# A change to a kernel

A Trainium2 kernel in Tile. Each change is traced through the code before it is run; then its result is given, and at the end why.

## The inputs

From the reference program:

~~~python
D_MODEL = 1024
BATCH = 1
SEQ = 256
DEPTH = 2
CHUNK = 64
N_MEM = 256
ROPE_THETA = 10000.0
LN_EPS = 1e-5
POOL_GROUPS = 4
POOL_GROUP_DIM = 128
POOL_WINDOWS = (2, 4, 8, 16)
POOL_WIDTH = POOL_GROUPS * POOL_GROUP_DIM
ATT_HEADS = 8
ATT_HEAD_DIM = 64
ATT_WIDTH = ATT_HEADS * ATT_HEAD_DIM
IDX_HEADS = 8
IDX_HEAD_DIM = 64
TOPK_MAX = 256
Q_BLOCK = 128
MEM_HEADS = 4
MEM_HEAD_DIM = 128
MEM_WIDTH = MEM_HEADS * MEM_HEAD_DIM
N_BRANCH = 3
BRANCH_WIDTH = 512
IN_WIDTHS = (POOL_WIDTH, ATT_WIDTH, ATT_WIDTH, ATT_WIDTH, IDX_HEADS * IDX_HEAD_DIM,
             IDX_HEAD_DIM, IDX_HEADS, MEM_WIDTH, N_BRANCH * D_MODEL)
D_IN = sum(IN_WIDTHS)
N_EXPERTS = 16
N_GROUPS = 4
EXPERTS_PER_GROUP = N_EXPERTS // N_GROUPS
TOP_K_EXPERTS = 2
GROUP_SCORE_TOPK = 2
D_EXPERT = 512
MOE_BLOCK = 128
DN_ALPHA = (2 * DEPTH) ** 0.25
DN_BETA = (8 * DEPTH) ** -0.25
kernel_name = 'hybrid_pool_dsa_mem_moe_deepnorm'
_drawn_inputs = setup_inputs
def setup_inputs(seed: int = 0) -> dict:
    key = jax.random.key(seed)
    ks = jax.random.split(key, 20)
    f32 = jnp.float32
    nrm = lambda k, shape, scale: jax.random.normal(k, shape, f32) * scale
    return {
        'x': nrm(ks[0], (BATCH, SEQ, D_MODEL), 1.0),
        'mem': nrm(ks[1], (BATCH, N_MEM, D_MODEL), 1.0),
        'positions': jnp.broadcast_to(jnp.arange(SEQ, dtype=jnp.int32)[None], (BATCH, SEQ)),
        'w_in': nrm(ks[2], (DEPTH, D_MODEL, D_IN), D_MODEL ** -0.5),
        'b_in': nrm(ks[3], (DEPTH, D_IN), 0.02),
        'pool_w': nrm(ks[4], (DEPTH, POOL_GROUPS, POOL_GROUP_DIM, POOL_GROUP_DIM), POOL_GROUP_DIM ** -0.5),
        'pool_scale': 1.0 + nrm(ks[5], (DEPTH, POOL_WIDTH), 0.02),
        'w_mem_kv': nrm(ks[6], (DEPTH, D_MODEL, 2 * MEM_WIDTH), D_MODEL ** -0.5),
        'w_br': nrm(ks[7], (DEPTH, N_BRANCH, BRANCH_WIDTH, D_MODEL), DN_BETA * BRANCH_WIDTH ** -0.5),
        'w_out': nrm(ks[8], (DEPTH, D_MODEL, D_MODEL), DN_BETA * D_MODEL ** -0.5),
        'ln1_g': 1.0 + nrm(ks[9], (DEPTH, D_MODEL), 0.02),
        'ln1_b': nrm(ks[10], (DEPTH, D_MODEL), 0.02),
        'w_router': nrm(ks[11], (D_MODEL, N_EXPERTS), D_MODEL ** -0.5),
        'router_bias': nrm(ks[12], (N_EXPERTS,), 0.01),
        'w1': nrm(ks[13], (DEPTH, N_EXPERTS, D_MODEL, D_EXPERT), D_MODEL ** -0.5),
        'w3': nrm(ks[14], (DEPTH, N_EXPERTS, D_MODEL, D_EXPERT), D_MODEL ** -0.5),
        'w2': nrm(ks[15], (DEPTH, N_EXPERTS, D_EXPERT, D_MODEL), DN_BETA * D_EXPERT ** -0.5),
        'ln2_g': 1.0 + nrm(ks[16], (DEPTH, D_MODEL), 0.02),
        'ln2_b': nrm(ks[17], (DEPTH, D_MODEL), 0.02),
    }
def setup_inputs(seed=0):
    import zlib
    import numpy as np
    out = dict(_drawn_inputs(seed))
    spreads = {}
    factors = {'b_in': 3.962, 'pool_scale': 6.046}
    for name, (base, spread) in spreads.items():
        noise = np.random.default_rng([zlib.crc32(name.encode()), seed]).standard_normal(out[name].shape)
        drawn = base * np.exp(spread * noise) if base else spread * noise
        out[name] = __import__('jax').numpy.asarray(drawn.astype(out[name].dtype))
    for name, factor in factors.items():
        out[name] = (out[name] * factor).astype(out[name].dtype)
    return out
~~~

## The kernel

This version passes the check below. Parts that the changes do not touch are left out, as marked.

~~~python
import math
from contextlib import ExitStack
import numpy as np
import concourse.bacc as _bacc
import concourse.bass as bass
import concourse.tile as tile
from concourse import mybir
from concourse.bass_utils import run_bass_kernel_spmd
F32 = mybir.dt.float32
F32R = mybir.dt.float32r
BF = mybir.dt.bfloat16
I32 = mybir.dt.int32
U32 = mybir.dt.uint32
AF = mybir.ActivationFunctionType
OP = mybir.AluOpType
AX = mybir.AxisListType
PSUM = bass.MemoryType.PSUM
D = 1024
T = 256
NL = 2
NE = 16
CAP = 64
ALPHA = float((2 * NL) ** 0.25)
EPS = 1e-5
WINDOWS = (2, 4, 8, 16)
LOOK = 2
BUDGET = (1.8, 1.3)
CREDIT = 2
DELAY = {}
HOOK = None
POOL_EVERY = 3
C_ID, C_RK, C_FIX, C_I4, C_SGN, C_INVF, C_TRI, C_N = 0, 128, 192, 256, 260, 261, 262, 390
P_BC, P_PS, P_LN, P_RB, P_WR, P_N = 0, 90, 98, 162, 178, 306
B_IQ, B_Q, B_K, B_MQ, B_U, B_G, B_IKW, NB = 0, 4, 8, 12, 16, 20, 44, 45
def body(tc, out, xT, xtok, memT, pos, cst, par, pw, vb, lnr, wi, wik, wm, wb, wo, w1, w3, w2):
    nc = tc.nc
    ctx = ExitStack()
    V, S, G = nc.vector, nc.scalar, nc.gpsimd
    ctx.enter_context(tc.manual_schedule())
    cp = ctx.enter_context(tc.tile_pool(name="cp", bufs=1))
    slots = ctx.enter_context(tc.tile_pool(name="slots", bufs=1))
    spl = ctx.enter_context(tc.tile_pool(name="spl", bufs=3))
    sm = ctx.enter_context(tc.tile_pool(name="sm", bufs=2))
    ps = ctx.enter_context(tc.tile_pool(name="ps", bufs=2, space=PSUM))
    def pj(name):
        return ps.tile([128, 512], F32, name=name, tag="pj", bufs=2)
    def at(name):
        return ps.tile([128, 512], F32, name=name, tag="at", bufs=4)
    def tr(name):
        return ps.tile([128, 512], F32, name=name, tag="tr", bufs=2)
    NH = 18
    fl_ = [f"H{i}" for i in range(NH)]
    held = {}
    stream = []
    live = {}
    nxt = [0]
    limit = [0]
    def take(name, shape, dt=F32):
        assert fl_, (name, sorted(held))
        h = fl_.pop(0)
        held[name] = h
        return slots.tile(shape, dt, name=name, tag=h)
    def pump():
        while nxt[0] < len(stream) and fl_ and len(live) < limit[0]:
            key, shape, src = stream[nxt[0]]
            t = take("ck_" + "_".join(map(str, key)), shape)
            nc.sync.dma_start(t, src)
            live[key] = t
            nxt[0] += 1
    def free(*names):
        for n in names:
            fl_.append(held.pop(n))
        pump()
    def ring(n):
        limit[0] = n
        pump()
    def get(*key):
        return live[key]
    def done(*key):
        live.pop(key)
        free("ck_" + "_".join(map(str, key)))
    def plan(l):
        def add(key, src, c):
            stream.append(((l,) + key, [128, src.shape[-1] // c, c], src.rearrange("p (k c) -> p k c", c=c)))
        pos_ = {"iq": 0, "q": 1, "k": 2, "v": 3, "mq": 4, "u": 5}
        order = ("iq", "ikw", "mk", "mv", "q", "k", "v", "u", "mq") if l == 0 else (
            "mk", "mv", "iq", "ikw", "q", "k", "v", "u", "mq")
        for nm in order:
# ... lines 89 to 109 left out
    C = cp.tile([128, C_N], F32, name="C")
    P = cp.tile([128, P_N], F32, name="P")
    xt = cp.tile([128, 2, D], F32, name="xt")
    ident = C[:, C_ID:C_ID + 128]
    wr = P[:, P_WR:P_WR + 128].rearrange("p (k e) -> p k e", e=16)
    tri = cp.tile([128, 128], BF, name="tri")
    ones = cp.tile([128, 128], BF, name="ones")
    onef = cp.tile([1, 128], F32, name="onef")
    half = cp.tile([128, 2], F32, name="half")
    gs8 = cp.tile([128, 2, 8], F32, name="gs8")
    cosT = cp.tile([128, T], F32, name="cosT")
    sinT = cp.tile([128, T], F32, name="sinT")
    def bc1(a, n):
        return a.rearrange("p (o k) -> p o k", o=1).broadcast_to([128, n, a.shape[-1]])
    def bcl(a, n):
        return a.rearrange("p (k o) -> p k o", o=1).broadcast_to([128, a.shape[-1], n])
    def bias(l, b):
        return P[:, P_BC + l * NB + b:P_BC + l * NB + b + 1]
    def ln_col(l, w, k):
        o = P_LN + (l * 4 + w) * 8 + k
        return P[:, o:o + 1]
# ... lines 131 to 133 left out
    chains = []
    flags = {}
    def tick():
        now[0] += 1
        for i in range(2):
            credit[i] = min(credit[i] + BUDGET[i], CREDIT * BUDGET[i])
        run_chains()
    def run_chains(all_=False):
        moved = True
        while moved and (min(credit) > 0 or all_):
            moved = False
            for ch in list(chains):
                if ch[1] is not None and not ch[1]():
                    continue
                ch[1] = None
                lab = (ch[2], ch[3])
                if lab in DELAY and lab not in waited and not all_:
                    waited.add(lab)
                    ch[1] = after(DELAY[lab])
                    moved = True
                    break
                label[0] = lab
                ch[3] += 1
                try:
                    r = next(ch[0])
                except StopIteration:
                    label[0] = None
                    chains.remove(ch)
                    moved = True
                    break
                label[0] = None
                if callable(r):
                    ch[1] = r
                else:
                    credit[0] -= r[0]
                    credit[1] -= r[1]
                moved = True
                break
    label = [None]
    waited = set()
    PE = HOOK(nc.tensor, label) if HOOK else nc.tensor
    def chain(g, name):
        chains.append([g, None, name, 0])
    def flag(*names):
        return lambda: all(n in flags for n in names)
    def after(n):
        t = now[0] + n
        return lambda: now[0] >= t
    deferred = []
    def run_deferred():
        while deferred:
            deferred.pop(0)()
    def unit(view, a, b, fn):
        queue.append((split(view, a, b), fn))
        run_deferred()
        if len(queue) > LOOK:
            step()
    def step():
        (h, lo), fn = queue.pop(0)
        fn(h, lo)
        tick()
    def flush():
        while queue:
            run_deferred()
            step()
        run_deferred()
    def settle():
        stuck = 0
        while chains and stuck < 64:
            n = now[0]
            k = [(len(chains), tuple(c[3] for c in chains))]
            run_chains(True)
            stuck = stuck + 1 if k[0] == (len(chains), tuple(c[3] for c in chains)) else 0
            now[0] += 1
        if chains:
            finish()
    def finish():
        flush()
        while chains:
            n = len(chains)
            run_chains(True)
            now[0] += 1
    def split_x(raw, nm):
        hi = take(nm + "_h", [128, 8, 256], F32R)
        lo = take(nm + "_l", [128, 8, 256], F32R)
        for q in range(4):
            qs = slice(2 * q, 2 * q + 2)
            S.copy(hi[:, qs], raw[:, qs])
            V.tensor_tensor(lo[:, qs], raw[:, qs], hi[:, qs].bitcast(F32), op=OP.subtract)
        return hi, lo
    nsplit = [0]
    def split(view, a, b):
        t = spl.tile([128, 2, 1024], F32R, name="wsp", tag="sp")
        hi = t[:, 0, 0:a * b].rearrange("p (a b) -> p a b", b=b)
        lo = t[:, 1, 0:a * b].rearrange("p (a b) -> p a b", b=b)
        S.copy(hi, view)
        nsplit[0] += 1
        (G if nsplit[0] % POOL_EVERY == 0 else V).tensor_tensor(lo, view, hi.bitcast(F32), op=OP.subtract)
        return hi, lo
    def mm3(p, ah, al, bh, bl, first, last):
        PE.matmul(p, ah, bh, start=first, stop=False)
        PE.matmul(p, ah, bl, start=False, stop=False)
        PE.matmul(p, al, bh, start=False, stop=last)
    def unit_cm(l, nm, i, c, x, evac, m=128, last=False):
        ck = get(l, nm, i)
        def fn(h, lo):
            p = pj(nm)[0:m, 0:256]
            for k in range(8):
                mm3(p, h[:, k], lo[:, k], x[0][:, k], x[1][:, k], k == 0, k == 7)
            evac(p)
        unit(ck[:, :, c * m:(c + 1) * m], 8, m, fn)
        if last:
            done(l, nm, i)
    def units_cm4(l, nm, x, evac):
        for i in range(2):
            for c in range(2):
                def ev(p, b=2 * i + c):
                    evac(b, p)
                    if b == 3:
                        flags[nm] = 1
                unit_cm(l, nm, i, c, x, ev, last=c == 1)
    def units_tm(l, nm, x, evac):
        for hf in range(2):
            ck = get(l, nm, hf)
            box = []
            for u in range(2):
                def fn(h, lo, u=u, hf=hf, box=box):
                    if u == 0:
                        box.extend((at if hf else pj)(nm) for _ in range(2))
                    for i in range(2):
                        for kk in range(4):
                            k = 4 * u + kk
                            xs = slice(i * 128, (i + 1) * 128)
                            mm3(box[i][:, 0:256], x[0][:, k, xs], x[1][:, k, xs], h[:, kk], lo[:, kk], k == 0, k == 7)
                    if u == 1:
                        for i in range(2):
                            evac(i, hf, box[i][:, 0:256])
                        if hf == 1:
                            flags[nm] = 1
                unit(ck[:, 4 * u:4 * u + 4, :], 4, 256, fn)
            done(l, nm, hf)
    def swaps(s, t):
        for a, b in ((0, 32), (32, 0), (64, 96), (96, 64)):
            if a < 64:
                S.copy(s[a:a + 32], t[b:b + 32])
            else:
                V.tensor_copy(s[a:a + 32], t[b:b + 32])
                yield 0.6, 0.9
    def rotate(t, s, nb):
        G.tensor_tensor(s, s, bc1(sinT, nb), op=OP.mult)
        V.tensor_tensor(t, t, bc1(cosT, nb), op=OP.mult)
        yield 0.3 * nb, 0
        yield after(1)
        V.tensor_tensor(t, t, s, op=OP.add)
        yield 0.3 * nb, 0
    def rstd_of(mv):
        ve = sm.tile([128, 2], F32, name="ve", tag="ve")
        y = sm.tile([128, 2], F32, name="yn", tag="yn")
        z = sm.tile([128, 2], F32, name="zn", tag="zn")
        V.tensor_scalar(ve, mv[:, :, 1], EPS, None, op0=OP.add)
        G.tensor_tensor(y, ve, half[:, 0:2], op=OP.pow)
        V.tensor_tensor(z, y, y, op=OP.mult)
        V.tensor_tensor(z, z, ve, op=OP.mult)
        V.tensor_scalar(z, z, -0.5, 1.5, op0=OP.mult, op1=OP.add)
        V.tensor_tensor(y, y, z, op=OP.mult)
        return y
    def load_gb(l, w):
        gb = take("gb", [128, 2, D])
        o = (l * 4 + w) * D
        nc.gpsimd.dma_start(gb, bass.AP(tensor=lnr.tensor, offset=lnr.offset + o, ap=[[0, 128], [D, 2], [1, D]]))
        return gb
    def affine_pool(gb):
        for i in range(2):
            G.tensor_tensor(xt[:, i], xt[:, i], gb[:, 0], op=OP.mult)
            G.tensor_tensor(xt[:, i], xt[:, i], gb[:, 1], op=OP.add)
        free("gb")
    def row_pairs(nm, lhs, rhs, i):
        K = 128 * (i + 1)
        done_ = {}
        def box(h):
            if h % 4 == 0:
                for d in range(2):
                    done_[h + d] = at(nm).rearrange("p (a k) -> p a k", k=256)
                for hh in range(h, h + 4):
                    r = slice((hh % 2) * 64, (hh % 2) * 64 + 64)
                    PE.matmul(done_[h + hh % 2][:, (hh - h) // 2, 0:K], lhs[r, hh // 2, i * 128:(i + 1) * 128], rhs(r, hh),
                              start=True, stop=True)
            return done_[h]
        return box
    def rope_tables(posi):
        ang = sm.tile([128, T], F32, name="ang", tag="e0")
# ... lines 325 to 334 left out
        n = sm.tile([128, T], F32, name="n", tag="e2")
# ... lines 336 to 348 left out
        V.tensor_scalar(n, n, lim, -lim, op0=OP.min, op1=OP.max)
        V.tensor_scalar(sinT, sinT, rc[:, 0:1], None, op0=OP.mult)
        S.activation(cosT, n, AF.Sin)
        flags["rope"] = 1
        yield 1.6, 0.8
    posi = sm.tile([128, T], I32, name="posi", tag="e1")
    nc.sync.dma_start(posi, bass.AP(tensor=pos.tensor, offset=pos.offset, ap=[[0, 128], [1, T]]))
    rc = cp.tile([128, 2], F32, name="rc")
    nc.sync.dma_start(rc, cst[:, C_SGN:C_SGN + 2])
    xraw = take("xraw", [128, 8, 256])
    xv = xT.rearrange("p (k t) -> p k t", t=T)
    for hf in range(2):
        nc.sync.dma_start(xraw[:, 4 * hf:4 * hf + 4], xv[:, 4 * hf:4 * hf + 4])
    ring(1)
    nc.sync.dma_start(P, par)
    ring(2)
    nc.sync.dma_start(C, cst)
    ring(3)
    memraw = take("memraw", [128, 8, 256])
    nc.sync.dma_start(memraw, memT.rearrange("p (k t) -> p k t", t=T))
    ring(8)
    G.memset(ones, 1.0)
    G.memset(onef, 1.0)
    G.memset(half, -0.5)
    G.memset(gs8, -3.0e38)
    list(rope_tables(posi))
    X = {"x": split_x(xraw, "x")}
    free("xraw")
    def tables():
        yield after(3)
        V.tensor_copy(tri, C[:, C_TRI:C_TRI + 128])
        nc.gpsimd.dma_start(xt, xtok.rearrange("p (i d) -> p i d", d=D))
    chain(tables(), "tab")
    for l in range(NL):
        E = {"mem": mem_hl} if l else {}
        def mem_units():
            mem = E["mem"]
            mkv = take("mkv", [128, 2, 4, 256])
            E["mkv"] = mkv
            units_cm4(l, "mk", mem, lambda c, p: S.copy(mkv[:, 0, c], p))
            mvv = mkv[:, 1].rearrange("p (i a) t -> p i (a t)", i=2)
            units_tm(l, "mv", mem, lambda i, hf, p: S.copy(mvv[:, i, hf * 256:(hf + 1) * 256], p))
        if l:
            mem_units()
            finish()
            flags.clear()
            flags["mk"] = flags["mv"] = flags["rope"] = 1
            free("mem_h", "mem_l")
        x = X["x"]
        ring(9)
        vbt = sm.tile([128, 512], F32, name="vbt", tag="vp", bufs=1)
        nc.gpsimd.dma_start(vbt, bass.AP(tensor=vb.tensor, offset=vb.offset + l * 512, ap=[[0, 128], [1, 512]]))
        iqs = take("iqs", [128, 2, 4, 256])
        us = take("us", [128, 2, 4, 256])
        iq, u = iqs[:, 0], us[:, 0]
        ikw = sm.tile([72, 256], F32, name="ikw", tag="e0")
        ikt = sm.tile([128, 2, 256], F32, name="ikt", tag="ikt", bufs=1)
        iw = sm.tile([128, 2, 8], F32, name="iw", tag="iw", bufs=1)
        bmask = [sm.tile([128, 256], F32, name="sc", tag=f"sc{i}", bufs=1) for i in range(2)]
        def c_index():
            yield flag("iq")
            yield from swaps(iqs[:, 1], iq)
            yield flag("ikw", "rope")
            for a in (0, 64):
                V.tensor_copy(ikt[a:a + 64, 0], ikw[0:64])
                V.tensor_copy(ikt[a:a + 32, 1], ikw[32:64])
                V.tensor_copy(ikt[a + 32:a + 64, 1], ikw[0:32])
            yield after(1)
            p = tr("iwt")
            for i in range(2):
                PE.transpose(p[:, i * 8:(i + 1) * 8], ikw[64:72, i * 128:(i + 1) * 128], ident[64:72, 64:72])
            V.tensor_scalar(iw, p[:, 0:16].rearrange("p (i h) -> p i h", h=8), 8.0 ** -0.5, 0.125,
                            op0=OP.mult, op1=OP.mult)
            yield after(1)
            yield from rotate(iq, iqs[:, 1], 4)
            yield after(1)
            yield from rotate(ikt[:, 0:1], ikt[:, 1:2], 1)
            ik = ikt[:, 0]
            yield after(1)
            for i in range(2):
                K = 128 * (i + 1)
                sc = bmask[i]
                box = row_pairs("idx", iq, lambda r, hh: ik[r, 0:K], i)
                for h in (0, 1, 4, 5):
                    p = box(h)
                    rel = sm.tile([128, 2, 256], F32, name="rel", tag="a2", bufs=4)
                    S.activation(rel[:, :, 0:K], p[:, :, 0:K], AF.Relu)
                    yield 0, 0.3 * (i + 1)
                    for a in range(2):
                        hh = h + 2 * a
                        if hh == 0:
                            V.tensor_scalar(sc[:, 0:K], rel[:, a, 0:K], iw[:, i, hh:hh + 1], None, op0=OP.mult)
                        else:
                            V.scalar_tensor_tensor(sc[:, 0:K], rel[:, a, 0:K], iw[:, i, hh:hh + 1], sc[:, 0:K],
                                                   op0=OP.mult, op1=OP.add)
                    yield 0.4 * (i + 1), 0
                V.memset(sc[0:64, K - 64:K], -3.0e38)
                for r in range(8):
                    m8 = sm.tile([128, 8], F32, name="m8", tag="m8")
                    V.max(m8, sc[:, 0:K])
                    V.match_replace(sc[:, 0:K], m8, sc[:, 0:K], -3.3e38)
                    yield 0.4 * (i + 1), 0
                V.tensor_scalar(sc[:, 0:K], sc[:, 0:K], float(np.float32(-3.3e38)), -1.0e30,
                                op0=OP.not_equal, op1=OP.mult)
            flags["idx"] = 1
        def c_rot():
            yield flag("q")
            if l == 0:
                free("mem_h", "mem_l")
            yield from swaps(us[:, 1], q)
            yield flag("k")
            yield from rotate(q, us[:, 1], 4)
            yield from swaps(us[:, 1], k_)
            yield after(2)
            yield from rotate(k_, us[:, 1], 4)
            yield after(1)
            flags["rot"] = 1
        def c_att():
# ... lines 467 to 469 left out
            for i in range(2):
                K = 128 * (i + 1)
                nk = i + 1
                mx = sm.tile([128, 8], F32, name="mx", tag="mx")
                nm = sm.tile([128, 8], F32, name="nm", tag="nm")
                su = sm.tile([128, 8], F32, name="su", tag="su")
# ... lines 476 to 519 left out
        def c_mem():
# ... lines 521 to 529 left out
            for i in range(2):
                ts_ = slice(i * 128, (i + 1) * 128)
                mx = sm.tile([128, 4], F32, name="mmx", tag="mmx")
                nm = sm.tile([128, 4], F32, name="mnm", tag="mnm")
                su = sm.tile([128, 4], F32, name="msu", tag="msu")
                for h2 in range(2):
                    p = at("ms").rearrange("p (a k) -> p a k", k=256)
                    for a in range(2):
                        h = 2 * h2 + a
                        PE.matmul(p[:, a], mq[:, h, ts_], mk[:, h], start=True, stop=True)
                    hs = slice(2 * h2, 2 * h2 + 2)
                    V.tensor_reduce(mx[:, hs], p, axis=AX.X, op=OP.max)
                    V.tensor_scalar(nm[:, hs], mx[:, hs], -msc, None, op0=OP.mult)
                    for a in range(2):
                        h = 2 * h2 + a
# ... lines 545 to 548 left out
                for h in range(4):
                    V.tensor_scalar(pp[:, h], pp[:, h], su[:, h:h + 1], None, op0=OP.mult)
                yield 0.9, 0
                yield after(2)
                for h in range(0, 4, 2):
                    p = tr("mtr")
# ... lines 555 to 559 left out
                    yield 0, 0.5
                yield after(1)
                for h in range(4):
                    p = tr("mav")
                    for b in range(2):
                        PE.matmul(p[:, 0:128], mvv[:, b, h * 128:(h + 1) * 128], pTv[:, h, b], start=b == 0, stop=b == 1)
                    S.copy(memo[:, 0, h, ts_], p[:, 0:128])
                    V.tensor_tensor(memo[:, 1, h, ts_], p[:, 0:128], memo[:, 0, h, ts_].bitcast(F32), op=OP.subtract)
                    yield 0.2, 0.2
            free("mp", "mkv", "vm")
            flags["memo"] = 1
        def c_pool():
            yield flag("u")
            pwt = sm.tile([128, 4, 128], F32, name="pwt", tag="vp", bufs=1)
            nc.gpsimd.dma_start(pwt, pw[l].rearrange("p (g e) -> p g e", e=128))
            pl = take("pl", [128, 2, 4, 256], F32R)
            E["pl"] = pl
            pab = take("pab", [128, 2, 4, 256])
            cur = u
            for g in range(4):
                dst = pab[:, g % 2]
                w = WINDOWS[g] // 2
                V.tensor_copy(dst[:, g:4, 0:w], cur[:, g:4, 0:w])
                V.tensor_tensor(dst[:, g:4, w:T], cur[:, g:4, w:T], cur[:, g:4, 0:T - w], op=OP.add)
                yield 0.3 * (4 - g), 0
                cur = dst
            for g in range(4):
                a = pab[:, g % 2, g]
                V.tensor_tensor(a[:, 0:16], a[:, 0:16], C[:, C_FIX + 16 * g:C_FIX + 16 * g + 16], op=OP.mult)
                V.scalar_tensor_tensor(u[:, g], a, 1.0 / WINDOWS[g], u[:, g], op0=OP.mult, op1=OP.subtract)
                yield 0.5, 0
            yield after(1)
            for g in range(4):
                a = pab[:, g % 2, g]
                p = tr("pm")[:, 0:256]
                PE.matmul(p, pwt[:, g], u[:, g], start=True, stop=True)
                o = P_PS + l * 4 + g
                V.tensor_scalar(a, p, P[:, o:o + 1], None, op0=OP.mult)
                S.copy(pl[:, 0, g], a)
                V.tensor_tensor(pl[:, 1, g], a, pl[:, 0, g].bitcast(F32), op=OP.subtract)
                yield 1.0, 0.3
            free("us", "pab")
            flags["pl"] = 1
        for nm, g in (("idx", c_index()), ("rot", c_rot()), ("att", c_att()), ("mem", c_mem()), ("pool", c_pool())):
            chain(g, nm + str(l))
        def ev_bias(t, b0):
            return lambda c, p: S.activation(t[:, c], p, AF.Identity, bias=bias(l, b0 + c))
        units_cm4(l, "iq", x, ev_bias(iq, B_IQ))
        def ev(p):
            S.activation(ikw, p, AF.Identity, bias=bias(l, B_IKW)[0:72])
            flags["ikw"] = 1
# ... lines 611 to 619 left out
        units_cm4(l, "q", x, ev_bias(q, B_Q))
        ring(3)
        units_cm4(l, "k", x, ev_bias(k_, B_K))
        units_tm(l, "v", x, lambda i, hf, p: V.tensor_tensor(
            vv[:, i, hf * 256:(hf + 1) * 256], p, vbt[:, hf * 256:(hf + 1) * 256], op=OP.add))
        E["dsa"] = take("dsa", [128, 2, 4, 256], F32R)
        E["pp"] = take("pp", [128, 8, 256])
        E["pT"] = take("pT", [128, 2048])
        units_cm4(l, "u", x, ev_bias(u, B_U))
        units_cm4(l, "mq", x, ev_bias(mq, B_MQ))
        gt = {}
        def c_sig():
            yield flag("att", "memo")
            for b in range(0, 24, 4):
                yield lambda: "raw" + str(b + 3) in flags or "sig" in flags
                n = len([c for c in range(b, b + 4) if "raw" + str(c) in flags])
                if n:
                    t = gt[b // 8][:, b % 8:b % 8 + n]
                    S.activation(t, t, AF.Sigmoid)
                    yield 0, 0.3 * n
                if n < 4:
                    break
        chain(c_sig(), f"sig{l}")
        for gi in range(12):
            n = gi // 4
            if gi % 4 == 0:
                gt[n] = take(f"g{n}", [128, 8, 256])
            for c in range(2):
                def ev(p, b=2 * gi + c):
                    raw = "att" not in flags or "memo" not in flags
                    S.activation(gt[b // 8][:, b % 8], p, AF.Identity if raw else AF.Sigmoid, bias=bias(l, B_G + b))
                    flags["raw" + str(b) if raw else "sig"] = 1
                unit_cm(l, "g", gi, c, x, ev, last=c == 1)
        settle()
        mg = []
        def begin_wb():
            free("x_h", "x_l")
            mg.extend(take("mg_" + a, [128, 8, 256], F32R) for a in "hl")
            ring(9)
            return load_gb(l, 0)
        brs = (E["pl"], E["dsa"], E["memo"])
        for c in range(8):
            ck = get(l, "wb", c)
            box = {}
            def wb_mm(h, lo, n, k0):
                p = (pj("wb") if n < 2 else tr("wb"))[:, 0:256]
                for k in range(4):
                    mm3(p, h[:, k0 + k], lo[:, k0 + k], brs[n][:, 0, k], brs[n][:, 1, k], k == 0, k == 3)
                return p
            def fa(h, lo, c=c, box=box):
                if c == 0:
                    E["gb"] = begin_wb()
                m = sm.tile([128, 256], F32, name="m", tag="e0")
                m2 = sm.tile([128, 256], F32, name="m2", tag="e2")
                box["m"], box["m2"] = m, m2
                p = wb_mm(h, lo, 0, 0)
                V.tensor_tensor(m, p, gt[0][:, c], op=OP.mult)
                p = wb_mm(h, lo, 1, 4)
                V.tensor_tensor(m2, p, gt[1][:, c], op=OP.mult)
                (V if c == 7 else G).tensor_tensor(m, m, m2, op=OP.add)
            def fb(h, lo, c=c, box=box):
                m = box["m"]
                m3 = sm.tile([128, 256], F32, name="m3", tag="e1")
                p = wb_mm(h, lo, 2, 0)
                V.tensor_tensor(m3, p, gt[2][:, c], op=OP.mult)
                V.tensor_tensor(m, m, m3, op=OP.add)
                def fin():
                    S.copy(mg[0][:, c], m)
                    V.tensor_tensor(mg[1][:, c], m, mg[0][:, c].bitcast(F32), op=OP.subtract)
                deferred.append(fin)
# ... lines 690 to 692 left out
        st = sm.tile([128, 2, 4, 6], F32, name="st", tag="st")
        po = {}
        for g, kq in ((0, 0), (1, 0), (0, 1), (1, 1), (2, 0), (2, 1), (3, 0), (3, 1)):
            ck = get(l, "wo", g)
            def fo(h, lo, g=g, kq=kq):
# ... lines 698 to 705 left out
                if kq == 1:
                    for i in range(2):
                        xs = xt[:, i, g * 256:(g + 1) * 256]
                        V.scalar_tensor_tensor(xs, xs, ALPHA, po[g][i][:, 0:256], op0=OP.mult, op1=OP.add)
                        V.bn_stats(st[:, i, g], xs)
            unit(ck[:, 4 * kq:4 * kq + 4], 4, 256, fo)
            if kq == 1:
                done(l, "wo", g)
        flush()
        free("g0", "g1", "g2", "dsa", "memo", "pl")
        ring(13)
        free("mg_h", "mg_l")
        mv = sm.tile([128, 2, 2], F32, name="mvar", tag="mvar")
        for i in range(2):
            V.bn_aggr(mv[:, i], st[:, i])
        y = rstd_of(mv)
        nh = [take("nh_h", [128, 2, D], F32R), take("nh_l", [128, 2, D], F32R)]
        for i in range(2):
            V.tensor_scalar(xt[:, i], xt[:, i], mv[:, i, 0:1], y[:, i:i + 1], op0=OP.subtract, op1=OP.mult)
        wrg = sm.tile([128, 8, 16], F32, name="wrg", tag="wrg", bufs=1)
        crow = sm.tile([1, 16], F32, name="crow", tag="crow", bufs=1)
# ... lines 727 to 731 left out
        V.tensor_copy(crow, p[0:1, 0:16])
        nT = take("nT", [128, 8, 256])
        for k2 in range(4):
            p = tr("xtr") if k2 % 2 == 0 else pj("xtr")
            for i in range(2):
                for kk in range(2):
                    k = 2 * k2 + kk
                    PE.transpose(p[:, kk * 256 + i * 128:kk * 256 + (i + 1) * 128],
                                 xt[:, i, k * 128:(k + 1) * 128], ident)
            dst = nT[:, 2 * k2:2 * k2 + 2].rearrange("p k t -> p (k t)")
            if k2 % 2 == 0:
                S.copy(dst, p)
            else:
                V.tensor_copy(dst, p)
        for i in range(2):
            S.copy(nh[0][:, i], xt[:, i])
        lg = tr("rt")
        for i in range(2):
# ... lines 750 to 754 left out
        def rt(shape, name, dt=F32):
            return sm.tile(shape, dt, name=name, tag="r_" + name, bufs=1)
# ... lines 757 to 807 left out
        PT, PQ = {}, {}
        def onehot(qd):
            Pq = sm.tile([128, 2, 256], F32R, name="Pq", tag="a2", bufs=4)
            PQ[qd] = Pq
            for i in range(2):
                V.tensor_tensor(Pq[:, i].rearrange("p (e r) -> p e r", r=64), bc1(C[:, C_RK:C_RK + 64], 4),
                                bcl(rkm[:, i, 4 * qd:4 * qd + 4], 64), op=OP.is_equal)
        def gather(qd):
            Pq = PQ[qd]
            for c in range(8):
                o = (tr("gx") if c % 2 == 0 else pj("gx"))[:, 0:256]
                for i in range(2):
                    for hl in range(2):
                        PE.matmul(o, nh[hl][:, i, c * 128:(c + 1) * 128], Pq[:, i],
                                  start=i == 0 and hl == 0, stop=i == 1 and hl == 1)
                if c % 2 == 0:
                    S.activation(xg[:, c], o, AF.Identity, bias=ln_col(l, 1, c), scale=ln_col(l, 0, c))
                else:
                    V.tensor_scalar(xg[:, c], o, ln_col(l, 0, c), ln_col(l, 1, c), op0=OP.mult, op1=OP.add)
        def gates_moe():
            tmp = rt([128, 2, 16], "tmp")
            V.tensor_tensor(tmp, mb, sco, op=OP.mult)
            ws = rt([128, 2], "ws")
            V.tensor_reduce(ws, tmp, axis=AX.X, op=OP.add)
            V.reciprocal(ws, ws)
            V.tensor_tensor(Gt, tmp, bcl(ws, 16), op=OP.mult)
            V.scalar_tensor_tensor(Go, rkv[:, 0:2], float(CAP), Gt, op0=OP.is_ge, op1=OP.mult)
            cm = rt([128, 1], "cm")
            V.tensor_reduce(cm, rkv[:, 2], axis=AX.X, op=OP.max)
            V.tensor_scalar(fl, cm[0:1], float(CAP), None, op0=OP.is_gt)
        def placement(qd):
            Pq = PQ.pop(qd)
# ... lines 840 to 850 left out
                for i in range(2):
                    PE.transpose(p[:, jj * 256 + i * 128:jj * 256 + (i + 1) * 128],
                                 Pq[:, i, jj * 128:(jj + 1) * 128].bitcast(F32), ident)
            t = sm.tile([128, 2, 256], F32R, name="PT", tag="a2", bufs=4)
            V.tensor_copy(t, p.rearrange("p (j t) -> p j t", t=256))
            PT[qd] = t
        def overflow():
            v_ = nc.values_load(fl[0:1, 0:1], min_val=0, max_val=1)
            with tc.If(v_ > 0):
                xo = spl.tile([128, 8, 256], F32, name="xo", tag="sp")
                for k in range(8):
                    p = tr("oxt")
                    for i in range(2):
                        PE.matmul(p[:, i * 128:(i + 1) * 128], nh[0][:, i, k * 128:(k + 1) * 128].bitcast(F32),
                                  ident, start=True, stop=False)
                        PE.matmul(p[:, i * 128:(i + 1) * 128], nh[1][:, i, k * 128:(k + 1) * 128].bitcast(F32),
                                  ident, start=False, stop=True)
                    V.tensor_scalar(xo[:, k], p[:, 0:256], ln_col(l, 0, k), ln_col(l, 1, k), op0=OP.mult, op1=OP.add)
                for e in range(NE):
                    yo = [at("yo") for _ in range(4)]
                    for f in range(4):
                        wt = spl.tile([128, 2, 8, 128], F32, name="wt", tag="sp")
                        fs = slice(f * 128, (f + 1) * 128)
                        nc.sync.dma_start(wt[:, 0], w1[l, e].rearrange("p (k c) -> p k c", c=512)[:, :, fs])
                        nc.sync.dma_start(wt[:, 1], w3[l, e].rearrange("p (k c) -> p k c", c=512)[:, :, fs])
                        w2t = spl.tile([128, 2048], F32, name="w2t", tag="sp")
                        nc.sync.dma_start(w2t[:, 0:1024], w2[l, e].rearrange("p (k c) -> p k c", c=1024)[:, f])
                        ph = [pj("oh1"), pj("oh3")]
                        for w in range(2):
                            for k in range(8):
                                PE.matmul(ph[w][:, 0:256], wt[:, w, k], xo[:, k], start=k == 0, stop=k == 7)
                        ht = w2t[:, 1024:1280]
                        S.activation(ht, ph[0][:, 0:256], AF.Silu)
                        V.tensor_tensor(ht, ht, ph[1][:, 0:256], op=OP.mult)
                        for i in range(2):
                            for hf in range(2):
                                PE.matmul(yo[2 * i + hf], ht[:, i * 128:(i + 1) * 128], w2t[:, hf * 512:(hf + 1) * 512],
                                          start=f == 0, stop=f == 3)
                    for i in range(2):
                        for hf in range(2):
                            xs = xt[:, i, hf * 512:(hf + 1) * 512]
                            V.scalar_tensor_tensor(xs, yo[2 * i + hf], Go[:, i, e:e + 1], xs, op0=OP.mult, op1=OP.add)
        st2 = sm.tile([128, 2, 2, 6], F32, name="st2", tag="st")
        def combine(j, yt, stats=False):
            for i in range(2):
                for hf in range(2):
                    p = tr("cb")
                    for hl in range(2):
                        PE.matmul(p, PT[j // 2][:, j % 2, i * 128:(i + 1) * 128], yt[:, hl, hf], start=hl == 0, stop=hl == 1)
                    xs = xt[:, i, hf * 512:(hf + 1) * 512]
                    if j == 0:
                        V.scalar_tensor_tensor(xs, xs, ALPHA, p, op0=OP.mult, op1=OP.add)
                    else:
                        V.tensor_tensor(xs, xs, p, op=OP.add)
                    if stats:
                        V.bn_stats(st2[:, i, hf], xs)
        onehot(0)
        gather(0)
        affine_pool(E["gb"])
        ring(15)
        gates_moe()
        onehot(1)
        prev = None
        for j in range(NE // 2):
            qd, jj = j // 2, j % 2
            if j == NE // 2 - 1 and l + 1 < NL:
                mem_hl = split_x(get(l + 1, "memraw", 0), "mem")
                done(l + 1, "memraw", 0)
                ring(8)
            if j == NE // 2 - 2:
                free("nh_h", "nh_l")
            if j == 1:
                combine(*prev)
                prev = None
                overflow()
            eA, eB = 2 * j, 2 * j + 1
            hp = {}
            hs = spl.tile([128, 4, 512], F32, name="hs", tag="sp")
            for nm in ("w1", "w3"):
                p = at("h" + nm)
                for hh in range(2):
                    for kk in range(4):
                        k = 4 * hh + kk
                        for a, e in ((0, eA), (1, eB)):
                            o = jj * 128 + a * 64
                            PE.matmul(p[a * 64:(a + 1) * 64], xg[:, k, o:o + 64], get(l, nm, e, hh)[:, kk],
                                      start=k == 0, stop=k == 7)
# ... lines 938 to 940 left out
                if nm == "w1":
                    S.activation(hs[:, 0], p, AF.Silu)
            V.tensor_tensor(hs[:, 1], hs[:, 0], hp["w3"], op=OP.mult)
            if jj == 0:
                placement(qd)
            if prev is not None:
                combine(*prev)
            if jj == 1 and qd < 3:
                gather(qd + 1)
                if qd < 2:
                    onehot(qd + 2)
            if j == NE // 2 - 1:
                free("xg")
            p = tr("ht")
            for f in range(4):
                PE.transpose(p[:, f * 128:(f + 1) * 128], hs[:, 1, f * 128:(f + 1) * 128], ident)
            S.copy(hs[:, 2], p)
            hT = hs[:, 2].rearrange("p (f s) -> p f s", s=128)
            yp = [pj("y"), pj("y")]
            for f in range(4):
                for hf in range(2):
                    for a, e in ((0, eA), (1, eB)):
                        PE.matmul(yp[hf][a * 64:(a + 1) * 64], hT[:, f, a * 64:(a + 1) * 64],
                                  get(l, "w2", e, f // 2)[:, f % 2, hf * 512:(hf + 1) * 512], start=f == 0, stop=f == 3)
                if f % 2 == 1:
                    done(l, "w2", eA, f // 2)
                    done(l, "w2", eB, f // 2)
            yt = spl.tile([128, 2, 2, 512], F32R, name="yt", tag="sp")
            for hf in range(2):
                S.activation(yt[:, 0, hf], yp[hf], AF.Copy, scale=gsl[:, j:j + 1])
                V.scalar_tensor_tensor(yt[:, 1, hf], yp[hf], gsl[:, j:j + 1], yt[:, 0, hf].bitcast(F32),
                                       op0=OP.mult, op1=OP.subtract)
            prev = (j, yt)
        if l + 1 == NL:
            gb = load_gb(l, 2)
        last_yt = prev[1]
        def tail_stats():
            combine(NE // 2 - 1, last_yt, True)
            mv2 = sm.tile([128, 2, 2], F32, name="mvar2", tag="mvar")
            for i in range(2):
                V.bn_aggr(mv2[:, i], st2[:, i])
            return mv2
        if l + 1 < NL:
            def next_x(l=l):
                mv2 = tail_stats()
                gb = load_gb(l, 2)
                yield 4.8, 0
                y2 = rstd_of(mv2)
                for i in range(2):
                    V.tensor_scalar(xt[:, i], xt[:, i], mv2[:, i, 0:1], y2[:, i:i + 1], op0=OP.subtract, op1=OP.mult)
                yield 2.6, 0
                xr = take("xraw", [128, 8, 256])
                hi = take("x_h", [128, 8, 256], F32R)
                lo = take("x_l", [128, 8, 256], F32R)
                for k in range(8):
                    p, o = tr("xtr"), 0
                    for i in range(2):
                        PE.transpose(p[:, o + i * 128:o + (i + 1) * 128], xt[:, i, k * 128:(k + 1) * 128], ident)
                    if k % 2 == 0:
                        S.activation(xr[:, k], p[:, o:o + 256], AF.Identity, bias=ln_col(l, 3, k), scale=ln_col(l, 2, k))
                    else:
                        V.tensor_scalar(xr[:, k], p[:, o:o + 256], ln_col(l, 2, k), ln_col(l, 3, k), op0=OP.mult, op1=OP.add)
                        qs = slice(k - 1, k + 1)
                        S.copy(hi[:, qs], xr[:, qs])
                        V.tensor_tensor(lo[:, qs], xr[:, qs], hi[:, qs].bitcast(F32), op=OP.subtract)
                        yield 0.9, 0.9
                X["x"] = (hi, lo)
                free("xraw")
                affine_pool(gb)
            chain(next_x(), "nx")
        else:
            mv2 = tail_stats()
            y2 = rstd_of(mv2)
            for i in range(2):
                for hf in range(2):
                    xs = xt[:, i, hf * 512:(hf + 1) * 512]
                    V.scalar_tensor_tensor(xs, xs, mv2[:, i, 0:1], gb[:, 0, hf * 512:(hf + 1) * 512], op0=OP.subtract, op1=OP.mult)
                    V.scalar_tensor_tensor(xs, xs, y2[:, i:i + 1], gb[:, 1, hf * 512:(hf + 1) * 512], op0=OP.mult, op1=OP.add)
                    nc.sync.dma_start(out[0, i * 128:(i + 1) * 128, hf * 512:(hf + 1) * 512], xs)
    ctx.close()
def constants():
    c = np.zeros((128, C_N), np.float32)
# ... lines 1023 to 1031 left out
    c[:, C_INVF] = inv[p % 32]
    c[:, C_TRI:C_TRI + 128] = p[:, None] < p[None, :]
    return c
def kmajor(w):
    return np.ascontiguousarray(w.reshape(-1, 128, w.shape[-1]).transpose(1, 0, 2)).reshape(128, -1)
def kernel(x, mem, positions, w_in, b_in, pool_w, pool_scale, w_mem_kv, w_br, w_out, ln1_g, ln1_b,
           w_router, router_bias, w1, w3, w2, ln2_g, ln2_b):
    A = lambda a: np.asarray(a)
    x, mem, w_in, b_in = A(x), A(mem), A(w_in), A(b_in)
    w_mem_kv, w_br, w_out, w1, w3, w2 = A(w_mem_kv), A(w_br), A(w_out), A(w1), A(w3), A(w2)
    segs = {"iq": 2048, "q": 512, "k": 1024, "v": 1536, "mq": 2632, "u": 0}
    starts = [segs[n] + 256 * i for n in ("iq", "q", "k", "v", "mq", "u") for i in range(2)]
# ... lines 1044 to 1076 left out
    aps = {n: nc.dram_tensor(n, a.shape, mybir.dt.from_np(a.dtype), kind="ExternalInput").ap() for n, a in arr.items()}
    o = nc.dram_tensor("out_0_dram", (1, T, D), F32, kind="ExternalOutput").ap()
# ... lines 1079 to 1083 left out
~~~

## The check

Each version is built for the chip and then run in the instruction-level simulator with its race detector on. The run must end, and the outputs must be finite and agree with the reference within bounds. A version can fail by a data race, a semaphore race, a deadlock, NaN or inf, wrong values, a read of memory that it has not written, or a refusal by the build. The simulator fills memory that was never written with NaN and refuses most reads of bytes that still belong to an earlier tile. Tile gives a tile its slot at its first write; tiles of one tag take their slots in the order in which the code first writes them, while other ready work may be reordered; a deadlock over slots is found when the kernel is built.

## Change 1, to the kernel above

~~~diff
--- before.py
+++ after.py
@@ -39,7 +39,7 @@
     ctx.enter_context(tc.manual_schedule())
     cp = ctx.enter_context(tc.tile_pool(name="cp", bufs=1))
     slots = ctx.enter_context(tc.tile_pool(name="slots", bufs=1))
-    spl = ctx.enter_context(tc.tile_pool(name="spl", bufs=3))
+    spl = ctx.enter_context(tc.tile_pool(name="spl", bufs=1))
     sm = ctx.enter_context(tc.tile_pool(name="sm", bufs=2))
     ps = ctx.enter_context(tc.tile_pool(name="ps", bufs=2, space=PSUM))
     def pj(name):
@@ -48,7 +48,7 @@
         return ps.tile([128, 512], F32, name=name, tag="at", bufs=4)
     def tr(name):
         return ps.tile([128, 512], F32, name=name, tag="tr", bufs=2)
-    NH = 18
+    NH = 20
     fl_ = [f"H{i}" for i in range(NH)]
     held = {}
     stream = []
@@ -207,9 +207,9 @@
             now[0] += 1
         if chains:
             finish()
-    def finish():
+    def finish(upto=None):
         flush()
-        while chains:
+        while chains and upto not in flags:
             n = len(chains)
             run_chains(True)
             now[0] += 1
@@ -223,7 +223,11 @@
         return hi, lo
     nsplit = [0]
     def split(view, a, b):
-        t = spl.tile([128, 2, 1024], F32R, name="wsp", tag="sp")
+        r = nsplit[0] % 3
+        if r == 2:
+            t = slots.tile([128, 2, 1024], F32R, name="wsp", tag=held["sp3"])
+        else:
+            t = spl.tile([128, 2, 1024], F32R, name="wsp", tag=f"sp{r}")
         hi = t[:, 0, 0:a * b].rearrange("p (a b) -> p a b", b=b)
         lo = t[:, 1, 0:a * b].rearrange("p (a b) -> p a b", b=b)
         S.copy(hi, view)
@@ -379,8 +383,14 @@
         V.tensor_copy(tri, C[:, C_TRI:C_TRI + 128])
         nc.gpsimd.dma_start(xt, xtok.rearrange("p (i d) -> p i d", d=D))
     chain(tables(), "tab")
+    def begin_layer(l):
+        take("sp3", [128, 2048])
+        aux = take("aux", [128, 2048])
+        nc.gpsimd.dma_start(aux[:, 1024:1536], bass.AP(tensor=vb.tensor, offset=vb.offset + l * 512, ap=[[0, 128], [1, 512]]))
+        nc.gpsimd.dma_start(aux[:, 1536:2048], pw[l])
+        return aux
     for l in range(NL):
-        E = {"mem": mem_hl} if l else {}
+        E = {"mem": mem_hl, "aux": next_aux} if l else {"aux": begin_layer(0)}
         def mem_units():
             mem = E["mem"]
             mkv = take("mkv", [128, 2, 4, 256])
@@ -390,21 +400,21 @@
             units_tm(l, "mv", mem, lambda i, hf, p: S.copy(mvv[:, i, hf * 256:(hf + 1) * 256], p))
         if l:
             mem_units()
-            finish()
+            finish("x")
             flags.clear()
             flags["mk"] = flags["mv"] = flags["rope"] = 1
             free("mem_h", "mem_l")
         x = X["x"]
         ring(9)
-        vbt = sm.tile([128, 512], F32, name="vbt", tag="vp", bufs=1)
-        nc.gpsimd.dma_start(vbt, bass.AP(tensor=vb.tensor, offset=vb.offset + l * 512, ap=[[0, 128], [1, 512]]))
+        aux = E["aux"]
+        vbt = aux[:, 1024:1536]
         iqs = take("iqs", [128, 2, 4, 256])
         us = take("us", [128, 2, 4, 256])
         iq, u = iqs[:, 0], us[:, 0]
         ikw = sm.tile([72, 256], F32, name="ikw", tag="e0")
-        ikt = sm.tile([128, 2, 256], F32, name="ikt", tag="ikt", bufs=1)
+        ikt = aux[:, 0:512].rearrange("p (a t) -> p a t", t=256)
         iw = sm.tile([128, 2, 8], F32, name="iw", tag="iw", bufs=1)
-        bmask = [sm.tile([128, 256], F32, name="sc", tag=f"sc{i}", bufs=1) for i in range(2)]
+        bmask = [aux[:, 512 + 256 * i:768 + 256 * i] for i in range(2)]
         def c_index():
             yield flag("iq")
             yield from swaps(iqs[:, 1], iq)
@@ -570,8 +580,7 @@
             flags["memo"] = 1
         def c_pool():
             yield flag("u")
-            pwt = sm.tile([128, 4, 128], F32, name="pwt", tag="vp", bufs=1)
-            nc.gpsimd.dma_start(pwt, pw[l].rearrange("p (g e) -> p g e", e=128))
+            pwt = aux[:, 1536:2048].rearrange("p (g e) -> p g e", e=128)
             pl = take("pl", [128, 2, 4, 256], F32R)
             E["pl"] = pl
             pab = take("pab", [128, 2, 4, 256])
@@ -653,7 +662,7 @@
         settle()
         mg = []
         def begin_wb():
-            free("x_h", "x_l")
+            free("x_h", "x_l", "aux")
             mg.extend(take("mg_" + a, [128, 8, 256], F32R) for a in "hl")
             ring(9)
             return load_gb(l, 0)
@@ -712,8 +721,8 @@
             if kq == 1:
                 done(l, "wo", g)
         flush()
-        free("g0", "g1", "g2", "dsa", "memo", "pl")
-        ring(13)
+        free("g0", "g1", "g2", "dsa", "memo", "pl", "sp3")
+        ring(15)
         free("mg_h", "mg_l")
         mv = sm.tile([128, 2, 2], F32, name="mvar", tag="mvar")
         for i in range(2):
@@ -857,7 +866,7 @@
         def overflow():
             v_ = nc.values_load(fl[0:1, 0:1], min_val=0, max_val=1)
             with tc.If(v_ > 0):
-                xo = spl.tile([128, 8, 256], F32, name="xo", tag="sp")
+                xo = spl.tile([128, 8, 256], F32, name="xo", tag="sp0")
                 for k in range(8):
                     p = tr("oxt")
                     for i in range(2):
@@ -869,19 +878,19 @@
                 for e in range(NE):
                     yo = [at("yo") for _ in range(4)]
                     for f in range(4):
-                        wt = spl.tile([128, 2, 8, 128], F32, name="wt", tag="sp")
+                        wt = spl.tile([128, 2, 8, 128], F32, name="wt", tag="sp1")
                         fs = slice(f * 128, (f + 1) * 128)
                         nc.sync.dma_start(wt[:, 0], w1[l, e].rearrange("p (k c) -> p k c", c=512)[:, :, fs])
                         nc.sync.dma_start(wt[:, 1], w3[l, e].rearrange("p (k c) -> p k c", c=512)[:, :, fs])
-                        w2t = spl.tile([128, 2048], F32, name="w2t", tag="sp")
-                        nc.sync.dma_start(w2t[:, 0:1024], w2[l, e].rearrange("p (k c) -> p k c", c=1024)[:, f])
                         ph = [pj("oh1"), pj("oh3")]
                         for w in range(2):
                             for k in range(8):
                                 PE.matmul(ph[w][:, 0:256], wt[:, w, k], xo[:, k], start=k == 0, stop=k == 7)
-                        ht = w2t[:, 1024:1280]
+                        ht = sm.tile([128, 256], F32, name="ht", tag="e0")
                         S.activation(ht, ph[0][:, 0:256], AF.Silu)
                         V.tensor_tensor(ht, ht, ph[1][:, 0:256], op=OP.mult)
+                        w2t = spl.tile([128, 1024], F32, name="w2t", tag="sp1")
+                        nc.sync.dma_start(w2t, w2[l, e].rearrange("p (k c) -> p k c", c=1024)[:, f])
                         for i in range(2):
                             for hf in range(2):
                                 PE.matmul(yo[2 * i + hf], ht[:, i * 128:(i + 1) * 128], w2t[:, hf * 512:(hf + 1) * 512],
@@ -907,7 +916,7 @@
         onehot(0)
         gather(0)
         affine_pool(E["gb"])
-        ring(15)
+        ring(17)
         gates_moe()
         onehot(1)
         prev = None
@@ -925,7 +934,7 @@
                 overflow()
             eA, eB = 2 * j, 2 * j + 1
             hp = {}
-            hs = spl.tile([128, 4, 512], F32, name="hs", tag="sp")
+            hs = spl.tile([128, 4, 512], F32, name="hs", tag="sp0")
             for nm in ("w1", "w3"):
                 p = at("h" + nm)
                 for hh in range(2):
@@ -965,7 +974,7 @@
                 if f % 2 == 1:
                     done(l, "w2", eA, f // 2)
                     done(l, "w2", eB, f // 2)
-            yt = spl.tile([128, 2, 2, 512], F32R, name="yt", tag="sp")
+            yt = spl.tile([128, 2, 2, 512], F32R, name="yt", tag="sp1")
             for hf in range(2):
                 S.activation(yt[:, 0, hf], yp[hf], AF.Copy, scale=gsl[:, j:j + 1])
                 V.scalar_tensor_tensor(yt[:, 1, hf], yp[hf], gsl[:, j:j + 1], yt[:, 0, hf].bitcast(F32),
@@ -1006,7 +1015,13 @@
                         yield 0.9, 0.9
                 X["x"] = (hi, lo)
                 free("xraw")
-                affine_pool(gb)
+                flags["x"] = 1
+                for i in range(2):
+                    for o, op in ((0, OP.mult), (1, OP.add)):
+                        yield after(4)
+                        G.tensor_tensor(xt[:, i], xt[:, i], gb[:, o], op=op)
+                free("gb")
+            next_aux = begin_layer(l + 1)
             chain(next_x(), "nx")
         else:
             mv2 = tail_stats()
~~~

### Trace

1. The hunks, in order.
- `spl` goes from `bufs=3` to `bufs=1`; every `spl` tag has one slot.
- `NH` 18 to 20: two more `slots` tags.
- `finish(upto)` stops once a flag is set.
- `split` rotates over tags `sp0`, `sp1` and `held["sp3"]` in `slots`.
- `begin_layer` takes `sp3` and `aux` [128, 2048] and loads `vb` into `aux[:, 1024:1536]`, `pw[l]` into `aux[:, 1536:2048]`.
- `finish("x")` between layers.
- `vbt`, `ikt`, `bmask`, `pwt` become views of `aux`; tags `vp`, `ikt`, `sc0`, `sc1` go.
- `begin_wb` frees `aux`; `sp3` is freed after `wo`; rings 13 to 15 and 15 to 17.
- `overflow`: `xo` on `sp0`, `wt` and `w2t` on `sp1`, `ht` on `e0`, the `w2t` load moved after `ht`.
- `hs` on `sp0`, `yt` on `sp1`.
- `next_x` sets `flags["x"]`, spreads the GpSimd affine over yields; `begin_layer(l + 1)` precedes the chain.

2. SBUF. Each H tag is 2048 × 4 = 8192 B: +16384 B. `spl` goes from 3 × 8192 to `sp0` and `sp1`, 8192 B each: −8192 B. Removed `sm` tags: `vp` 2048, `ikt` 2048, `sc0` and `sc1` 1024 each: −6144 B. Net +2048 B per partition. The full total needs tiles in left-out lines (757 to 807) and cannot be formed; no verdict rests on it.

3. Handle count. `sp3` and `aux` are two extra held names against two extra handles, so up to `begin_wb` the free list is as long as before. After `wo` both are free, and the rings rise by 2 (13 to 15, 15 to 17), matching. At `begin_layer(1)` two handles are needed: `ring(8)` at j = 7 lowered the limit, and `xg` and chunks have been freed since, so the arithmetic again mirrors the old count plus two. `gb` is freed later than before in `next_x`, about 16 ticks into layer 1, which holds one more handle then; the exact count depends on `plan`, which is left out.

4. `split` rotation. Does a split tile get written while its slot's earlier tile still has readers later in program order? `unit` appends the split and then steps only `if len(queue) > LOOK`. Split 0 (`sp0`), 1 (`sp1`), 2 (`sp3`) are written, then fn 0 runs; split 3 takes `sp0` after fn 0 has been traced. At most three are live, on three distinct tags. `nsplit[0]` is read before its increment, so r runs 0, 1, 2 in strict rotation across layers. `flush()` empties the queue before `sp3` is freed. `begin_layer(l + 1)` restores `held["sp3"]` before `mem_units` of layer 1. The tile returned by `take("sp3", ...)` is never written, so it is given no slot. The rotation closes on `LOOK = 2`.

5. `aux` views. `ikt` 0:512, `bmask` 512:768 and 768:1024, `vbt` 1024:1536, `pwt` 1536:2048: disjoint. `ikt` is written on all 128 partitions by the copies for a = 0 and 64 before `rotate`. `sc[:, 0:K]` is first written at `hh == 0`. Both DMAs are issued in `begin_layer` before any reader; `pw[l]` is [128, 512] by the old `p (g e)` rearrange. `aux` is freed at `fa` with c = 0, after `settle()`; the mask reads in c_att are left out.

6. `finish("x")`. In layer 1, `flags["x"]` is set by `next_x` after `X["x"] = (hi, lo)`, so `x = X["x"]` gets the new pair. `flags.clear()` follows, and the remaining steps of `next_x` wait only on `after(4)`. The four GpSimd ops on `xt` precede the `wo` update, since `settle()` drains chains. `take("gb")` in `begin_wb` follows `free("gb")` for the same reason.

7. `hs` on one slot. hs(j) is last read by the `yp` matmuls through `hT`; hs(j+1) is first written by the Silu of the next trip, later in program order. At j = 1, `xo` in `overflow` takes `sp0` after hs(0)'s last reader and before hs(1). No cycle arises on `sp0`.

8. `yt` on one slot in the expert loop. yt(0) is read by `combine(*prev)` at the top of j = 1, before `overflow()` puts `wt` on `sp1`. For j = 2 to 7, `combine(*prev)` reads yt(j−1) mid-trip and yt(j) is written at the end of the trip. Inside `overflow`, `w2t` is loaded after the `ph` matmuls that read `wt`, and the next `wt` follows the `yo` matmuls that read `w2t`; `ht` now has its own `e0` tile. These alternate cleanly.

9. The last `yt` of layer 0. yt(7) holds `sp1`. Its last reader is `combine(NE // 2 - 1, last_yt, True)` in `tail_stats`, which for l = 0 is the first statement of the generator `next_x`. `chain` only appends it; it first runs in `run_chains`, reached from `tick()` at the end of `step()`. Does a split claim `sp1` before that?

10. Layer 1 begins with `mem_units`, after `flush()` left the queue empty. `units_cm4("mk")` calls `unit` four times: the first three splits, n, n+1, n+2, are all written before the first `step()`, because the queue first exceeds `LOOK` at the third. Three consecutive values cover r = 0, 1, 2, so one of them is on `sp1` whatever n is. Its `S.copy(hi, view)` and the subtract on VectorE (r = 1 gives `nsplit % 3 == 2` after the increment) wait for yt(7) to be released, which needs the `combine` matmuls traced later.

11. Does that close a cycle? The kernel runs under `tc.manual_schedule()`, and the subtract stands on VectorE ahead of the adds of `combine`. The Trainium skill, "PSUM — Partial Sum Buffer", states that the ScalarE and VectorE queues are strict FIFO and that matmuls run in program order. `combine` takes four `tr("cb")` tiles on two slots: the third, (i = 1, hf = 0), needs `V.tensor_tensor(xs, xs, p, op=OP.add)` on the first to finish. That add is queued behind the blocked subtract. So matmuls 5 to 8, which read yt(7), wait on VectorE, which waits on the release of yt(7). On ScalarE, the evacuation `S.copy(mkv[:, 0, c], p)` of the first unit is also behind the blocked copy.

12. How did three shared slots behave? The first three splits also preceded `combine` there, with yt(7) live, hs(7) released and one slot free: the third split needed a slot held by yt(7) or split n. That version passes, so the in-order reading of step 11 is too strong: the builder moved other ready work past the waiting write. With reordering, `combine` depends on PT, yt(7), `tr` and `xt` only, none of which needs the blocked split. It can issue first, release yt(7), and the `sp1` split follows. Step 11 is corrected: no slot cycle is forced, as `tr` tiles and `sp1` tiles each keep their own tag order.

13. Weighing. No certain fault appears. The riskiest new access is the `sp1` split write over yt(7); it is closed by `combine(NE // 2 - 1, last_yt, True)`, which does not depend on any split. A slot deadlock there remains possible, ahead of the 2048 B growth and the later `free("gb")`. The forecast is a pass.

Verdict before the run: it passes the check (chance of passing: 57 in 100).

### Result

The version deadlocked.

~~~text
DeadlockException: Deadlock detected!
Tile wsp_6422 (needed by I-6423, InstTensorCopy from kernel.py::233) is waiting for a slot of tag 'sp1' of pool 'spl' (bufs=1); all of that tag's slots are held by yt_6409.
Tile cb_6466 (needed by I-6467, InstMatmult from kernel.py::908) is waiting for a slot of tag 'tr' of pool 'ps' (bufs=2); all of that tag's slots are held by cb_6456, cb_6461.
Tile ck_1_v_0_6684 (needed by I-6685, InstDMACopy from kernel.py::67) is waiting for a slot of tag 'H15' of pool 'slots' (bufs=1); all of that tag's slots are held by ck_1_mk_0_6293.
If the tiles on a line above must be live at the same time, raise bufs= for their tag or give some of them another tag.
  line 1094, in kernel: with tile.TileContext(nc) as tc:
~~~

## Trying a fix

Step 11 found this cycle and step 12 wrongly withdrew it: `wsp_6422` waits for `sp1`, held by `yt_6409`; `cb_6466` waits for `tr`, held by `cb_6456` and `cb_6461`. The `r == 1` split subtracts on VectorE; giving `sp1` to `r == 2`, which subtracts on GpSimd, cures it.

~~~diff
--- before.py
+++ after.py
@@ -225,8 +225,8 @@
     def split(view, a, b):
         r = nsplit[0] % 3
-        if r == 2:
+        if r == 1:
             t = slots.tile([128, 2, 1024], F32R, name="wsp", tag=held["sp3"])
         else:
-            t = spl.tile([128, 2, 1024], F32R, name="wsp", tag=f"sp{r}")
+            t = spl.tile([128, 2, 1024], F32R, name="wsp", tag=f"sp{r // 2}")
         hi = t[:, 0, 0:a * b].rearrange("p (a b) -> p a b", b=b)
         lo = t[:, 1, 0:a * b].rearrange("p (a b) -> p a b", b=b)
~~~

Layer 1 likely starts at r = 0: its first two splits take `sp0` and `sp3`, and only the third waits for yt(7), on ScalarE and GpSimd. TensorE and VectorE can then finish `combine`, as before the change. The phase rests on left-out lines, though the passing version implies it. The 2048 B of growth and the later `free("gb")` may hide another fault, but a pass is likelier. Chance of passing: 83 in 100.

The patched version passed the check.

The pass confirms that `combine` gets through once the `sp1` split subtracts on GpSimd and comes third, so that no VectorE subtract waits behind its `S.copy(hi, view)`; the patched version was not run on a chip. It cures the fault for the check and keeps the change, but the third split still waits for yt(7). The forecast guessed at left-out lines for r = 0. The deadlock message bears the guess out: `ck_1_mk_0`, which only the first two splits read, is still held, and the `cb` tiles that hold `tr` were written behind the first unit's matmuls, so the second split was the one on `sp1`. "the passing version implies it" is false: with three shared slots, the third split could take the first split's slot. This r = 0 start must hold if units are added.

## Why change 1 failed

A write that waits for a slot, or work that waits for that write, must not stand, on an in-order engine, ahead of work that the slot's release needs. The one-slot limit comes from `bufs=1`; the deadlock bears out the engine order that step 11 read. Before the change, the third split could take the first split's slot: the matmuls that release it are traced before `combine` and need nothing behind the waiting write.

On a chip. The build stops while the instructions are being ordered, so no program exists and nothing reaches a chip.

The trace in hindsight. Step 12 assumed that, before the change, the third split also had to wait for `combine`. The first split's slot is released by the `mm3` matmuls of the first unit, which `step()` traces in `fn(h, lo)` before `tick()` starts `next_x`. The kernel before the change thus passes in strict order and proves no reordering. Step 12's "It can issue first" and "no slot cycle is forced" are refuted by the deadlock, and step 13's "No certain fault appears" and "closed by `combine`" are false for the same reason. Step 11's remark on `S.copy(mkv[:, 0, c], p)` is not needed for the cycle: `combine` does not wait for that copy. The later `free("gb")` and the 2048 B growth stand in the patched version too.

To carry over. When a shared multi-slot tag is split into one-slot tags, check for each tile whether the next tile of its tag is written before its last reader is traced, across the layer boundary and deferred generators too, and on which engines that write, and the work that depends on it, waits. Before citing the old version as proof of reordering, check which other slot it could take.
